# A change to a kernel

A Trainium2 kernel in Tile for eight cores. Each change is traced through the code before it is run; then its result is given, and at the end why.

## The inputs

From the reference program:

~~~python
D_MODEL = 1024
BATCH = 1
SEQ = 1024
DEPTH = 1
DN_HEADS = 8
DN_DK = 128
DN_DV = 128
DN_CONV = 4
DN_CHUNK = 64
DIL_GROUPS = ((128, 1), (512, 4), (2048, 16))
DIL_HEADS = 4
DIL_DH = 128
ATT_BLOCK = 128
NORM_EPS = 1e-6
N_DIL = len(DIL_GROUPS)
DN_QK_W = DN_HEADS * DN_DK
DN_V_W = DN_HEADS * DN_DV
DIL_W = DIL_HEADS * DIL_DH
PROJ_SIZES = (DN_QK_W, DN_QK_W, DN_V_W, DN_V_W, DN_HEADS, DN_HEADS,
              N_DIL * DIL_W, N_DIL * DIL_W, N_DIL * DIL_W, DIL_W, D_MODEL, D_MODEL)
PROJ_W = sum(PROJ_SIZES)
kernel_name = "hybrid_deltanet_dilated_alibi_block"
_drawn_inputs = setup_float32
def setup_float32(seed: int = 0) -> dict:
    key = jax.random.key(0)
    ks = jax.random.split(key, 12)
    f32 = jnp.float32
    x = jax.random.normal(ks[0], (BATCH, SEQ, D_MODEL), f32)
    norm_w = 1.0 + 0.01 * jax.random.normal(ks[1], (DEPTH, D_MODEL), f32)
    w_in = jax.random.normal(ks[2], (DEPTH, D_MODEL, PROJ_W), f32) * D_MODEL ** -0.5
    conv_w = jax.random.normal(ks[3], (DEPTH, DN_CONV, 2 * DN_QK_W + DN_V_W), f32) * DN_CONV ** -0.5
    a_log = jnp.log(jax.random.uniform(ks[4], (DEPTH, DN_HEADS), f32, 1.0, 16.0))
    dt = jnp.exp(jax.random.uniform(ks[5], (DEPTH, DN_HEADS), f32, np.log(1e-3), np.log(1e-1)))
    dt_bias = dt + jnp.log(-jnp.expm1(-dt))
    dn_norm_w = 1.0 + 0.01 * jax.random.normal(ks[6], (DEPTH, DN_DV), f32)
    w_o_dn = jax.random.normal(ks[7], (DEPTH, DN_V_W, D_MODEL), f32) * DN_V_W ** -0.5
    w_o_dil = jax.random.normal(ks[8], (DEPTH, DIL_W, D_MODEL), f32) * DIL_W ** -0.5
    w_out = jax.random.normal(ks[9], (DEPTH, D_MODEL, D_MODEL), f32) * D_MODEL ** -0.5
    final_norm_w = 1.0 + 0.01 * jax.random.normal(ks[10], (D_MODEL,), f32)
    return {"x": x, "norm_w": norm_w, "w_in": w_in, "conv_w": conv_w, "a_log": a_log,
            "dt_bias": dt_bias, "dn_norm_w": dn_norm_w, "w_o_dn": w_o_dn, "w_o_dil": w_o_dil,
            "w_out": w_out, "final_norm_w": final_norm_w}
def setup_float32(seed=0):
    import zlib
    import numpy as np
    out = dict(_drawn_inputs(seed))
    spreads = {}
    factors = {'norm_w': 8.0, 'dn_norm_w': 8.0, 'final_norm_w': 5.84}
    for name, (base, spread) in spreads.items():
        noise = np.random.default_rng([zlib.crc32(name.encode()), seed]).standard_normal(out[name].shape)
        drawn = base * np.exp(spread * noise) if base else spread * noise
        out[name] = __import__('jax').numpy.asarray(drawn.astype(out[name].dtype))
    for name, factor in factors.items():
        out[name] = (out[name] * factor).astype(out[name].dtype)
    return out
def setup_inputs():
    return {k: jnp.asarray(v).astype(jnp.bfloat16) for k, v in setup_float32(0).items()}
~~~

## The kernel

This version passes the check below. Parts that the changes do not touch are left out, as marked.

~~~python
import numpy as np
import concourse.bass as bass
from concourse import mybir
BF = mybir.dt.bfloat16
F32 = mybir.dt.float32
F16 = mybir.dt.float16
ACTF = mybir.ActivationFunctionType
ALU = mybir.AluOpType
AX = mybir.AxisListType
EPS = 1e-6
C_QA, C_KA, C_VA, C_ZA, C_BA = 0, 1024, 2048, 3072, 4096
C_QB, C_KB, C_VB, C_ZB, C_GA, C_GB = 4112, 5648, 7184, 8720, 9232, 10256
LEVELS = (2, 4, 8, 16, 32, 64)
def input_shard_spec():
    return {"x": (None, ("core_a", "core_b", "hbm"), None)}
def _tables():
    import ml_dtypes
    bf = ml_dtypes.bfloat16
    t = np.arange(128)
    ident = np.eye(128, dtype=np.float32)
    minc = (t[:, None] <= t[None, :]).astype(np.float32)
    msx = (t[:, None] > t[None, :]).astype(np.float32)
# ... lines 23 to 28 left out
    for b in (1,) + LEVELS:
        i, j = t[:, None], t[None, :]
        lv.append(((i // (2 * b) == j // (2 * b)) & ((i // b) % 2 == 1) & ((j // b) % 2 == 0)).astype(np.uint16))
    cols = [lv[0]]
    for b, m in zip(LEVELS, lv[1:]):
        odd = np.arange(128).reshape(-1, 2, b)[:, 1].reshape(-1)
        cols.append(np.tile(m.T[:, odd], (1, 4)))
    masks = np.concatenate(cols, axis=1).astype(np.uint16)
    BIG = 1e30
    L = np.arange(128)
    d0 = np.zeros((2, 2, 128, 1152), np.float32)
    for par in range(2):
        base = np.array([2 * a + p for p in (par, 1 - par) for a in range(2)])
        k0 = (base[:, None] + 4 * np.arange(128)[None, :]).reshape(-1)
        k1 = np.concatenate([k0 + 512, (base[:, None] + 4 * np.arange(96, 128)[None, :]).reshape(-1)])
        for a in range(2):
            r = par + 2 * a
            dA = (r + 4 * L)[:, None] - k0[None, :]
            dB = (r + 4 * L + 512)[:, None] - k1[None, :]
            d = np.concatenate([dA, dB], axis=1)
            d0[par, a] = np.where((d >= 0) & (d <= 128), d, BIG)
    def g1(lq, lk):
        d = lq[:, None] - lk[None, :]
        return np.where((d >= 0) & (d <= 128), d, BIG)
    def g2(lq, lk):
        d = lq[:, None] - lk[None, :]
        ok = (d >= 0) & (d % 4 == 0) & (d // 4 <= 128)
        return np.where(ok, d // 4, BIG)
# ... lines 57 to 65 left out
def kernel(tc, ins, outs):
# ... lines 67 to 70 left out
    sq_d = nc.inline_tensor(sq_np, "c_sq")
    sqf_d = nc.inline_tensor(sqf_np, "c_sqf")
    mk_d = nc.inline_tensor(mk_np, "c_mk")
    d0_d = nc.inline_tensor(d0_np, "c_d0")
    d12_d = nc.inline_tensor(d12_np, "c_d12")
    sl_d = nc.inline_tensor(slopes_np, "c_sl")
    pid = nc.partition_id()
    hd = nc.snap(pid // 2)
    par = nc.snap(pid % 2)
    NL = 1 + len(LEVELS)
    import contextlib
    es = contextlib.ExitStack()
    with es:
        const = es.enter_context(tc.sbuf_pool(name="const", bufs=1))
        big = es.enter_context(tc.sbuf_pool(name="big", bufs=1))
        wk = es.enter_context(tc.sbuf_pool(name="wk", bufs=2))
        sm = es.enter_context(tc.sbuf_pool(name="sm", bufs=3))
        psA = es.enter_context(tc.psum_pool(name="psA", bufs=2))
        psB = es.enter_context(tc.psum_pool(name="psB", bufs=3))
        psC = es.enter_context(tc.psum_pool(name="psC", bufs=3))
        def PA(shape, dt=F32):
            return psA.tile(shape, dt, name="pa", tag="pa")
        def PB(shape, dt=F32):
            return psB.tile(shape, dt, name="pb", tag="pb")
        def PC(shape, dt=F32):
            return psC.tile(shape, dt, name="pc", tag="pc")
        xs = const.tile([128, 1024], BF, name="xs")
        sq = const.tile([128, 640], BF, name="sq")
        sqf = const.tile([128, 256], F32, name="sqf")
        mk = const.tile([128, 128 + (NL - 1) * 256], mybir.dt.uint16, name="mk")
        nw8 = const.tile([8, 128], BF, name="nw8")
        def load_cols(t, col, ks=slice(0, 8), eng=nc.sync):
            eng.dma_start(out=t, in_=w_in.rearrange("(k p) c -> p k c", p=128)[:, ks, col])
        dnww = big.tile([128, 4, 8, 128], BF, name="dnww", tag="dnw")
        wk_a, wv_a, wq_a, wz_a = (dnww[:, i] for i in range(4))
        wba = const.tile([128, 8, 16], BF, name="wba")
        cw = const.tile([128, 3, 4], BF, name="cw")
        hp = const.tile([128, 2], BF, name="hp")
        dnw = const.tile([128, 1], BF, name="dnw_")
        warm = const.tile([128, 1], F32, name="warm")
        XH = 640
        nc.sync.dma_start(out=xs[:, 0:XH], in_=x[:, 0:XH])
        nc.sync.dma_start(out=xs[:, XH:1024], in_=x[:, XH:1024])
        nc.vector.memset(warm[:], 0.0)
        nc.scalar.activation(warm[:], warm[:], ACTF.Softplus)
        nc.sync.dma_start(out=sq[:, 0:256], in_=sq_d[:, 0:256])
        nc.sync.dma_start(out=nw8[:], in_=ins["norm_w"][0].rearrange("(k p) -> k p", p=128))
        load_cols(wba[:], slice(C_BA, C_BA + 16))
        pid_a = nc.scalar.partition_id()
        load_cols(wk_a, bass.ds(C_KA + pid_a * 128, 128), eng=nc.scalar)
        load_cols(wv_a[:, 0:4], bass.ds(C_VA + pid * 128, 128), slice(0, 4))
        def load_cw(i):
            nc.sync.dma_start(out=cw[:, i, :], in_=ins["conv_w"][0].rearrange("j c -> c j")[bass.ds(pid * 128 + i * 1024, 128), :])
        nc.sync.dma_start(out=hp[:, 0:1], in_=ins["a_log"][0:1, bass.ds(pid, 1)].to_broadcast([128, 1]))
        nc.sync.dma_start(out=hp[:, 1:2], in_=ins["dt_bias"][0:1, bass.ds(pid, 1)].to_broadcast([128, 1]))
        load_cw(1)
        attw = big.tile([128, 10, 8, 128], BF, name="attw", tag="attw")
        d0 = const.tile([128, 2, 1152], BF, name="d0")
        d12 = const.tile([128, 768], BF, name="d12")
        slope = const.tile([128, 3], F32, name="slope")
        def loads():
            nc.sync.dma_start(out=sq[:, 256:640], in_=sq_d[:, 256:640])
            nc.sync.dma_start(out=sqf[:], in_=sqf_d[:, :])
            load_cols(wv_a[:, 4:8], bass.ds(C_VA + pid * 128, 128), slice(4, 8))
            load_cw(2)
            load_cw(0)
            nc.sync.dma_start(out=dnw[:], in_=ins["dn_norm_w"].rearrange("o c -> c o"))
            nc.sync.dma_start(out=mk[:], in_=mk_d[:, :])
            load_cols(wq_a, bass.ds(C_QA + pid * 128, 128))
            load_cols(attw[:, 3], bass.ds(C_KB + hd * 128, 128))
            load_cols(attw[:, 6], bass.ds(C_VB + hd * 128, 128))
            load_cols(attw[:, 0], bass.ds(C_QB + hd * 128, 128))
            for g in (1, 2):
                load_cols(attw[:, 3 + g], bass.ds(C_KB + g * 512 + hd * 128, 128))
                load_cols(attw[:, g], bass.ds(C_QB + g * 512 + hd * 128, 128))
            for a in range(2):
                nc.sync.dma_start(out=d0[:, a, :], in_=d0_d[bass.ds(par, 1), a].rearrange("o p f -> (o p) f"))
            nc.sync.dma_start(out=d12[:], in_=d12_d[:, :])
            nc.sync.dma_start(out=slope[:], in_=sl_d[bass.ds(pid, 1)].rearrange("o p f -> (o p) f"))
            for g in (1, 2):
                load_cols(attw[:, 6 + g], bass.ds(C_VB + g * 512 + hd * 128, 128))
            load_cols(attw[:, 9], bass.ds(C_ZB + hd * 128, 128))
            load_cols(wz_a, bass.ds(C_ZA + pid * 128, 128))
        wqb, wkb, wvb, wzb = [attw[:, i] for i in range(3)], [attw[:, 3 + i] for i in range(3)], [attw[:, 6 + i] for i in range(3)], attw[:, 9]
        perm, ident, minc, msx, cmask = (sq[:, i * 128:(i + 1) * 128] for i in range(5))
        mincf, permTf = sqf[:, 0:128], sqf[:, 128:256]
        lvm = [mk[:, 0:128].unsqueeze(1).to_broadcast([128, 4, 128])] + [mk[:, 128 + i * 256:384 + i * 256] for i in range(NL - 1)]
        uk = wk.tile([128, 1032], BF, name="u", tag="u")
        uv = wk.tile([128, 1032], BF, name="u", tag="u")
        nc.gpsimd.memset(uk[:, 0:8], 0.0)
        nc.gpsimd.memset(uv[:, 0:8], 0.0)
        mh = const.tile([128, 16], F32, name="mh")
        nc.gpsimd.memset(mh[:], -0.5)
        wpow = const.tile([128, 1], F32, name="wpow")
        nc.gpsimd.memset(wpow[:], 1.0)
        nc.gpsimd.tensor_tensor(out=wpow[:], in0=wpow[:], in1=mh[:, 0:1], op=ALU.pow)
        ones = const.tile([128, 128], BF, name="ones")
        nc.gpsimd.memset(ones[:], 1.0)
        onesf = const.tile([128, 128], F32, name="onesf")
        nc.gpsimd.memset(onesf[:], 1.0)
        id16 = const.tile([128, 128], F16, name="id16")
        identb = ident.unsqueeze(1).to_broadcast([128, 4, 128])
        Tb = [big.tile([128, 4, 128], BF, name=f"Tb{hf}") for hf in range(2)]
        Qb = [[big.tile([128, 4, 128], BF, name=f"Qb{hf}_{i}") for i in range(NL - 1)] for hf in range(2)]
        def after(inst, prev):
            tc.add_manual_dep(inst.ins, prev.ins.name, mybir.DependencyInfo(mybir.DependencyClass.NoSync, mybir.DependencyReason.DATA), reason="order")
            return inst
        def rsqrt(dst, src, n):
            return nc.gpsimd.tensor_tensor(out=dst, in0=src, in1=mh[:, 0:n], op=ALU.pow)
        meR = big.tile([128, 1056], F16, name="me")
        hR = big.tile([128, 8, 1056], F16, name="hT", tag="hT")
        me = meR[:, 0:1024].rearrange("p (k t) -> p k t", k=8)
        hT = hR[:, :, 0:1024].rearrange("p r (k t) -> p r k t", k=8)
        def hs(k, hf):
            return hT[:, hf * 4:hf * 4 + 4, k, :]
        def v4(p):
            return p[:].rearrange("p (n t) -> p n t", n=4)
        nwf = const.tile([128, 8], F32, name="nwf")
        wz = const.tile([128, 512], BF, name="wz")
        nc.vector.memset(wz[:], 0.0)
        junkA = wk.tile([128, 1024], BF, name="junkA", tag="t2k")
        junkD = wk.tile([128, 1024], BF, name="junkD", tag="t2k")
        ss = const.tile([128, 3], F32, name="ss")
        rs = const.tile([128, 1], F32, name="rs")
        dgn = const.tile([128, 128], F16, name="dgn")
        def turn(j):
            pt = (PB if j % 2 == 0 else PC)([128, 2, 128])
            for k2 in range(2):
                k = 2 * j + k2
                nc.tensor.matmul(pt[:, k2, :], xs[:, k * 128:(k + 1) * 128], dgn[:], start=True, stop=True)
            return pt
        def evac(j, pt):
            if j % 2:
                for k2 in range(2):
                    k = 2 * j + k2
                    nc.scalar.activation(me[:, k, :], pt[:, k2, :], ACTF.Copy, scale=nwf[:, k:k + 1])
            else:
                nc.vector.tensor_tensor(out=me[:, 2 * j:2 * j + 2, :], in0=pt[:], in1=nwf[:, 2 * j:2 * j + 2].unsqueeze(2).to_broadcast([128, 2, 128]), op=ALU.mult)
        def idle(n, cols=512):
            for i in range(n):
                nc.tensor.matmul(pw[:, 0:cols], wz[:, 0:128], wz[:, 0:cols], start=True, stop=True)
        hpf = const.tile([128, 2], F32, name="hpf")
        ea = const.tile([128, 1], F32, name="ea")
        def conv(u, idx, dve=(), prev=None):
            acc = []
            last_i = None
            for hf in range(2):
                a = wk.tile([128, 512], F32, name="cacc", bufs=4)
                for i in range(4):
                    o = 5 + i + hf * 512
                    w = cwf[:, idx, i:i + 1]
                    if hf in dve:
                        if i == 0:
                            after(nc.vector.tensor_scalar(out=a[:], in0=u[:, o:o + 512], scalar1=w, scalar2=None, op0=ALU.mult), prev)
                        else:
                            nc.vector.scalar_tensor_tensor(out=a[:], in0=u[:, o:o + 512], scalar=w, in1=a[:], op0=ALU.mult, op1=ALU.add)
                        continue
                    m = a if i == 0 else wk.tile([128, 512], F32, name="cm", bufs=1)
                    last_i = nc.gpsimd.tensor_tensor(out=m[:], in0=u[:, o:o + 512], in1=w.to_broadcast([128, 512]), op=ALU.mult)
                    if i:
                        last_i = nc.gpsimd.tensor_tensor(out=a[:], in0=a[:], in1=m[:], op=ALU.add)
                acc.append(a)
            return acc, last_i
        def silu(acc, name, prev):
            s = big.tile([128, 1024], BF, name=f"s_{name}")
            for hf in range(2):
                th = wk.tile([128, 512], BF, name="th")
                after(nc.scalar.activation(th[:], acc[hf][:], ACTF.Tanh), prev[0])
                after(nc.vector.scalar_tensor_tensor(out=s[:, hf * 512:(hf + 1) * 512], in0=th[:], scalar=1.0, in1=acc[hf][:], op0=ALU.add, op1=ALU.mult), prev[1])
            return s
        def sumsq(s):
            s2 = wk.tile([128, 1024], BF, name="s2", tag="hx")
            p = PB([128, 8])
            for n in range(8):
                if n % 4 == 0:
                    nc.scalar.activation(s2[:, n * 128:n * 128 + 512], s[:, n * 128:n * 128 + 512], ACTF.Square)
                nc.tensor.matmul(p[:, n:n + 1], s2[:, n * 128:(n + 1) * 128], ones[:, 0:1], start=True, stop=True)
            return p
        def uview(u, hf):
            return u[:, 8 + hf * 512:520 + hf * 512].rearrange("p (n l c) -> p n l c", n=4, c=4)
        def cview(p):
            return p[:].rearrange("p (n c l) -> p n l c", n=4, c=4)
        kT = big.tile([128, 1024], BF, name="s_k")
        def kconv(hf):
            p = PA([128, 512])
            for i in range(4):
                o = 5 + i + hf * 512
                nc.tensor.matmul(p[:], dg[:, i, :], uk[:, o:o + 512], start=(i == 0), stop=(i == 3))
            return p, wk.tile([128, 512], BF, name="th")
        def ktanh(c):
            nc.scalar.activation(c[1][:], c[0][:], ACTF.Tanh)
        def ksilu(hf, p, th):
            nc.vector.scalar_tensor_tensor(out=kT[:, hf * 512:(hf + 1) * 512], in0=th[:], scalar=1.0, in1=p[:], op0=ALU.add, op1=ALU.mult)
        bap = const.tile([128, 2, 8], F32, name="bap")
        beta = const.tile([128, 8], F32, name="beta")
        sp = const.tile([128, 8], F32, name="sp")
        nea = const.tile([128, 1], F32, name="nea")
        spb = sp[:].unsqueeze(2).to_broadcast([128, 8, 128])
        msg = big.tile([128, 8, 128], BF, name="msg")
        gam = big.tile([128, 8, 128], BF, name="gam")
        s2 = wk.tile([128, 1024], BF, name="s2", tag="hx")
        ssk = const.tile([128, 8], F32, name="ssk")
        cc_ = const.tile([128, 8], F32, name="cc_")
        NN = big.tile([128, 8, 128], BF, name="NN")
        cwf = const.tile([128, 3, 4], F32, name="cwf")
        dg = const.tile([128, 4, 128], BF, name="dg")
        U = [None, None]
        fills = Tb + Qb[0] + Qb[1]
        def fill(n):
            for t_ in fills[:n]:
                nc.vector.tensor_copy(out=t_[:], in_=identb)
            del fills[:n]
        def gamma_mm(hf):
            sl = slice(hf * 4, hf * 4 + 4)
            p = PB([128, 4, 128])
            nc.tensor.matmul(p[:], minc, msg[:, sl, :], start=True, stop=True)
            return p
        def kscale(hf):
            sl = slice(hf * 4, hf * 4 + 4)
            p = PB([128, 4])
            for n in range(4):
                nc.tensor.matmul(p[:, n:n + 1], s2[:, hf * 512 + n * 128:hf * 512 + (n + 1) * 128], ones[:, 0:1], start=True, stop=True)
            nc.vector.tensor_scalar(out=ssk[:, sl], in0=p[:], scalar1=EPS, scalar2=None, op0=ALU.add)
            rk2 = sm.tile([128, 4], F32, name="rk2")
            nc.vector.reciprocal(rk2[:], ssk[:, sl])
            nc.vector.scalar_tensor_tensor(out=cc_[:, sl], in0=rk2[:], scalar=-1.0, in1=beta[:, sl], op0=ALU.mult, op1=ALU.mult)
        def kk(hf):
            p = PC([128, 4, 128])
            for c in range(4):
                ts = slice((hf * 4 + c) * 128, (hf * 4 + c + 1) * 128)
                nc.tensor.matmul(p[:, c, :], kT[:, ts], kT[:, ts], start=True, stop=True)
            return p
        def tbase(hf, p):
            for c in range(4):
                n = hf * 4 + c
                nc.vector.scalar_tensor_tensor(out=NN[:, n, :], in0=p[:, c, :], scalar=cc_[:, n:n + 1], in1=gam[:, n, :], op0=ALU.mult, op1=ALU.mult)
            nc.vector.copy_predicated(out=Tb[hf][:], mask=lvm[0], data=NN[:, hf * 4:hf * 4 + 4, :])
        def ubase(hf):
            p = PB([128, 4, 128], BF)
            for c in range(4):
                nc.tensor.transpose(p[:, c, :], Tb[hf][:, c, :], ident)
            u = big.tile([128, 4, 128], BF, name=f"U{hf}")
            nc.scalar.copy(u[:], p[:])
            U[hf] = u
        def half(ap, b, par_):
            return ap.rearrange("p c (k e b) -> p (c k) e b", e=2, b=b)[:, :, par_, :]
        def halfc(ap, c, b, par_):
            return ap[:, c, :].rearrange("p (k e b) -> p k e b", e=2, b=b)[:, :, par_, :]
        def level(i, hf, part):
            b = LEVELS[i - 1]
            t, u, q_ = Tb[hf], U[hf], Qb[hf][i - 1]
            sh = dict(k=64 // b, b=b)
            if part == 0:
                p = PB([128, 256])
                for c in range(4):
                    nc.tensor.matmul(p[:, c * 64:(c + 1) * 64].rearrange("p (k b) -> p k b", **sh), NN[:, hf * 4 + c, :], halfc(u, c, b, 1), start=True, stop=True)
                r_ = nc.vector.copy_predicated(out=half(q_[:], b, 1), mask=lvm[i].rearrange("p (k b) -> p k b", b=b), data=p[:].rearrange("p (k b) -> p k b", b=b))
                return r_
            p = PB([128, 256])
            for c in range(4):
                nc.tensor.matmul(p[:, c * 64:(c + 1) * 64].rearrange("p (k b) -> p k b", **sh), t[:, c, :], halfc(q_, c, b, 1), start=True, stop=True)
            tl_a = nc.scalar.copy(half(u[:], b, 1), p[:].rearrange("p (k b) -> p k b", b=b))
            if i < NL - 1:
                p = PB([128, 256])
                for c in range(4):
                    nc.tensor.matmul(p[:, c * 64:(c + 1) * 64].rearrange("p (k b) -> p k b", **sh), q_[:, c, :], halfc(t, c, b, 0), start=True, stop=True)
                if hf:
                    nc.vector.tensor_copy(out=half(t[:], b, 0), in_=p[:].rearrange("p (k b) -> p k b", b=b))
                else:
                    nc.scalar.copy(half(t[:], b, 0), p[:].rearrange("p (k b) -> p k b", b=b))
            return tl_a
        kb0 = big.tile([128, 2, 2, 256], F16, name="kb0")
        def kbproj(p, ks):
            for k in ks:
                nc.tensor.matmul(p[:], wkb[0][:, k, :], hTp[:, k].rearrange("p a l -> p (a l)"), start=(k == 0), stop=(k == 7))
        def proj(p, w, hf, ks):
            for k in ks:
                nc.tensor.matmul(v4(p), w[:, k, :], hs(k, hf), start=(k == 0), stop=(k == 7))
        hTp = big.tile([128, 8, 2, 256], F16, name="hTp")
        ET = mybir.EngineType
        syn = const.tile([1, 8, 16], BF, name="syn")
        RG = [list(range(8))]
        with tc.manual_schedule(engines={ET.PE, ET.Activation, ET.DVE, ET.Pool, ET.SP}):
            with tc.collective(replica_groups=RG, shared_outs=[hR[:]], sems=4) as cc:
                pw = psA.tile([128, 512], F32, name="pw", tag="pa")
                idle(7)
                nc.scalar.activation(junkA[:, 0:XH], xs[:, 0:XH], ACTF.Square, accum_out=ss[:, 0:1])
                nc.vector.scalar_tensor_tensor(out=junkD[:, XH:1024], in0=xs[:, XH:1024], scalar=1.0, in1=xs[:, XH:1024], op0=ALU.mult, op1=ALU.mult, accum_out=ss[:, 1:2])
                nc.vector.scalar_tensor_tensor(out=ss[:, 2:3], in0=ss[:, 0:1], scalar=1024 * EPS, in1=ss[:, 1:2], op0=ALU.add, op1=ALU.add)
                rsqrt(rs[:], ss[:, 2:3], 1)
                pn = PB([128, 8])
                nc.tensor.matmul(pn[:], nw8[:], ident[0:8, 0:8], start=True, stop=True)
                nc.vector.tensor_scalar(out=dgn[:], in0=perm, scalar1=rs[:], scalar2=None, op0=ALU.mult)
                nc.vector.tensor_scalar(out=nwf[:], in0=pn[:], scalar1=32.0, scalar2=None, op0=ALU.mult)
                idle(1)
                pt = [turn(j) for j in range(4)]
                for j in range(4):
                    evac(j, pt[j])
                idle(2)
                pba = PB([128, 16])
                for k in range(8):
                    nc.tensor.matmul(pba[:], me[:, k, :], wba[:, k, :], start=(k == 0), stop=(k == 7))
                nc.vector.tensor_copy(out=meR[:, 1024:1040], in_=pba[:])
                nc.vector.tensor_tensor(out=meR[:, 1040:1056], in0=pba[:], in1=meR[:, 1024:1040], op=ALU.subtract)
                idle(6)
                ends = [256, 512, 768, 1056]
                for j in range(4):
                    cs = slice(256 * j, ends[j])
                    cc.remote_dma_broadcast_einops(hR[:, :, cs], meR[:, cs], remote_sem=cc.sems[j], repeat="R p f -> S p R f")
                nc.gpsimd.tensor_copy(out=sq[:, 256:257], in_=rs[:])
                loads()
                nc.gpsimd.tensor_copy(out=id16[:], in_=ident)
                for j in range(4):
                    cc.wait_inc(cc.sems[j], 16, acquire=[hR[:, :, 256 * j:ends[j]]])
            for k in range(8):
                last_htp = nc.gpsimd.tensor_copy(out=hTp[:, k].rearrange("p a (n l) -> p n a l", n=8), in_=hT[:, :, k, :].rearrange("p n (a q l) -> p q n a l", a=2, q=2)[:, bass.ds(par, 1)].rearrange("p q n a l -> p (q n) a l"))
                if k == 5:
                    for i in range(2):
                        nc.gpsimd.tensor_tensor(out=bap[:, i], in0=hR[:, :, 1024:1040][:, :, bass.ds(pid + 8 * i, 1)].rearrange("p r o -> p (r o)"), in1=hR[:, :, 1040:1056][:, :, bass.ds(pid + 8 * i, 1)].rearrange("p r o -> p (r o)"), op=ALU.add)
            for i in (2, 0):
                nc.gpsimd.tensor_scalar(out=cwf[:, i, :], in0=cw[:, i, :], scalar1=0.5, scalar2=None, op0=ALU.mult)
            nc.gpsimd.tensor_copy(out=syn[:, 0, :], in_=hTp[0:1, 7, 0, 0:16])
            fill(14)
            nc.vector.tensor_copy(out=hpf[:], in_=hp[:])
            nc.vector.tensor_scalar(out=cwf[:, 1, :], in0=cw[:, 1, :], scalar1=0.5, scalar2=None, op0=ALU.mult)
            for i in range(4):
                nc.vector.tensor_scalar(out=dg[:, i, :], in0=ident, scalar1=cwf[:, 1, i:i + 1], scalar2=None, op0=ALU.mult)
            pk = [PA([128, 512]) for hf in range(2)]
            pv_ = [PC([128, 512]) for hf in range(2)]
            for j in range(2):
                for w, pp in ((wk_a, pk), (wv_a, pv_)):
                    for hf in range(2):
                        proj(pp[hf], w, hf, range(2 * j, 2 * j + 2))
            proj(pk[0], wk_a, 0, range(4, 8))
            proj(pk[1], wk_a, 1, range(4, 8))
            nc.scalar.activation(sp[:], bap[:, 1], ACTF.Softplus, bias=hpf[:, 1:2])
            nc.scalar.activation(ea[:], hpf[:, 0:1], ACTF.Exp)
            pbe = PB([128, 8])
            nc.tensor.matmul(pbe[:], permTf, bap[:, 0], start=True, stop=True)
            def msk(hf):
                nc.vector.tensor_tensor(out=msg[:, hf * 4:hf * 4 + 4, :], in0=msx.unsqueeze(1).to_broadcast([128, 4, 128]), in1=spb[:, hf * 4:hf * 4 + 4, :], op=ALU.mult)
            nc.vector.tensor_copy(out=uview(uk, 0), in_=cview(pk[0]))
            msk(0)
            msk(1)
            nc.scalar.copy(uview(uk, 1), cview(pk[1]))
            nc.vector.tensor_scalar(out=nea[:], in0=ea[:], scalar1=-1.0, scalar2=None, op0=ALU.mult)
            c0 = kconv(0)
            g0 = gamma_mm(0)
            g1 = gamma_mm(1)
            c1 = (wk.tile([128, 512], F32, name="cacc", bufs=4), wk.tile([128, 512], BF, name="th"))
            def tap(i):
                w, u_ = cwf[:, 1, i:i + 1], uk[:, 517 + i:1029 + i]
                if i == 0:
                    nc.vector.tensor_scalar(out=c1[0][:], in0=u_, scalar1=w, scalar2=None, op0=ALU.mult)
                else:
                    nc.vector.scalar_tensor_tensor(out=c1[0][:], in0=u_, scalar=w, in1=c1[0][:], op0=ALU.mult, op1=ALU.add)
            nc.scalar.activation(beta[:], pbe[:], ACTF.Tanh, scale=0.5)
            ktanh(c0)
            nc.scalar.activation(gam[:, 0:4, :], g0[:], ACTF.Exp, scale=nea[:])
            nc.vector.tensor_scalar(out=beta[:], in0=beta[:], scalar1=0.5, scalar2=0.5, op0=ALU.mult, op1=ALU.add)
            tap(0)
            tap(1)
            ksilu(0, *c0)
            tap(2)
            tap(3)
            nc.scalar.activation(s2[:, 0:512], kT[:, 0:512], ACTF.Square)
            proj(pv_[0], wv_a, 0, range(4, 8))
            proj(pv_[1], wv_a, 1, range(4, 6))
# ... lines 439 to 444 left out
            nc.scalar.copy(uview(uv, 1), cview(pv_[1]))
            nc.scalar.activation(gam[:, 4:8, :], g1[:], ACTF.Exp, scale=nea[:])
            pq = [PA([128, 512]) for hf in range(2)]
            ksilu(1, *c1)
            tbase(0, kk0)
            nc.scalar.activation(s2[:, 512:1024], kT[:, 512:1024], ACTF.Square)
            proj(pq[0], wq_a, 0, range(8))
            proj(pq[1], wq_a, 1, range(0, 1))
# ... lines 453 to 458 left out
            uq = wk.tile([128, 1032], BF, name="u", tag="u")
            nc.gpsimd.memset(uq[:, 0:8], 0.0)
            nc.scalar.copy(uview(uq, 0), cview(pq[0]))
            proj(pq[1], wq_a, 1, range(4, 7))
# ... lines 463 to 479 left out
            nc.scalar.copy(kb0[:, 0].rearrange("p a l -> p (a l)"), pkb[:])
        last_t = [None, None]
        done = {(1, 0, 0), (1, 0, 1), (2, 0, 0), (2, 0, 1), (1, 1, 0), (1, 1, 1), (3, 0, 0), (2, 1, 0)}
        for i in range(1, NL):
# ... lines 484 to 487 left out
        vb0 = big.tile([128, 2, 4, 128], BF, name="vb0")
# ... lines 489 to 493 left out
        rk = const.tile([128, 8], F32, name="rk")
        rsqrt(rk[:], ssk[:], 8)
        br = const.tile([128, 8], F32, name="br")
        after(nc.vector.tensor_tensor(out=br[:], in0=beta[:], in1=rk[:], op=ALU.mult), last_t[0])
# ... lines 498 to 501 left out
        gcl = const.tile([128, 16], F32, name="gcl")
        nc.vector.tensor_copy(out=gcl[:], in_=pg[:])
        ee = const.tile([128, 24], F32, name="ee")
        nc.scalar.activation(ee[:, 0:16], gcl[:], ACTF.Exp, scale=nea[:])
        gd = const.tile([128, 8], F32, name="gd")
        nc.vector.tensor_tensor(out=gd[:], in0=gcl[:, 8:16], in1=gcl[:, 0:8], op=ALU.subtract)
        nc.scalar.activation(ee[:, 16:24], gd[:], ACTF.Exp, scale=nea[:])
        ce = const.tile([128, 8], F32, name="ce")
        nc.vector.tensor_tensor(out=ce[:], in0=cc_[:], in1=ee[:, 0:8], op=ALU.mult)
        kw = big.tile([128, 8, 128], BF, name="kw")
        kd = big.tile([128, 8, 128], BF, name="kd")
# ... lines 513 to 518 left out
        vb = big.tile([128, 8, 128], BF, name="vb", tag="msg")
# ... lines 520 to 523 left out
        wT = big.tile([128, 8, 128], BF, name="wT", tag="gam")
        uu, mx_ = [], []
        last_wn = []
        for hf in range(2):
            wn = big.tile([128, 4, 128], BF, name=f"wn{hf}", tag=f"Qb{hf}_0")
# ... lines 529 to 532 left out
            u_ = big.tile([128, 4, 128], BF, name=f"uu{hf}", tag=f"Qb{hf}_2")
# ... lines 534 to 538 left out
            m_ = big.tile([128, 4, 128], BF, name=f"mx{hf}", tag=f"Qb{hf}_1")
# ... lines 540 to 549 left out
        Sb = [big.tile([128, 4, 128], BF, name=f"Sb{hf}", tag=f"Qb{hf}_3") for hf in range(2)]
        S32 = None
        for n in range(7):
            pS = PB([128, 128])
            nc.tensor.matmul(pS[:], kd[:, n, :], uu[n // 4][:, n % 4, :], start=True, stop=(n == 0))
            S_n = Sb[(n + 1) // 4][:, (n + 1) % 4, :]
            S32_n = wk.tile([128, 128], F32, name="S32")
# ... lines 557 to 559 left out
            else:
                nc.tensor.matmul(pS[:], mx_[n // 4][:, n % 4, :], Sb[n // 4][:, n % 4, :], start=False, stop=True)
                last_s = nc.vector.scalar_tensor_tensor(out=S_n, in0=S32[:], scalar=ee[:, 8 + n:9 + n], in1=pS[:], op0=ALU.mult, op1=ALU.add)
                if n < 6:
                    nc.vector.scalar_tensor_tensor(out=S32_n[:], in0=S32[:], scalar=ee[:, 8 + n:9 + n], in1=pS[:], op0=ALU.mult, op1=ALU.add)
            S32 = S32_n
        mg = big.tile([128, 8, 128], BF, name="mg")
        last_mg = after(nc.gpsimd.tensor_tensor(out=mg[:], in0=minc.unsqueeze(1).to_broadcast([128, 8, 128]), in1=spb, op=ALU.mult), last_v)
        from concourse.libnrt import PhysicalAddress, get_dma_mask_from_physical, logical_to_physical_core_id
        RG = [list(range(8))]
# ... lines 570 to 582 left out
        vx = big.tile([128, 128], BF, name="vx")
# ... lines 584 to 587 left out
        wg = [big.tile([128, 8, 1024], BF, name="wga", tag="wga"), big.tile([128, 8, 1024], BF, name="wgb", tag="wgb")]
        fnw = const.tile([128, 1024], BF, name="fnw")
        for t in (wg[1][0:1, 0::4, 0:1], wg[0][0:1, 0::4, 0:1], fnw[0:1, 0:2]):
            nc.gpsimd.tensor_copy(out=t, in_=vb0[0:1, 1, 0, 0:2] if len(t.shape) == 2 else vb0[0:1, 1, 0, 0:2].unsqueeze(2))
        for i in (1, 0):
            for k in range(0, 8, 4):
# ... lines 594 to 596 left out
        for g_ in range(3):
# ... lines 598 to 600 left out
            t = big.tile([128, 2, 256], F16, name=f"qb{g_}")
            nc.scalar.activation(t[:].rearrange("p a l -> p (a l)"), p[:], ACTF.Copy, scale=128 ** -0.5)
            qb.append(t)
            if g_ == 0:
                t = kb0
            else:
# ... lines 607 to 609 left out
                t = big.tile([128, 2, 256], F16, name=f"kb{g_}")
                nc.scalar.copy(t[:].rearrange("p a l -> p (a l)"), p[:])
            kb.append(t)
        gamT = big.tile([128, 8, 128], BF, name="gamT", tag="NN")
        for hf in range(2):
            sl = slice(hf * 4, hf * 4 + 4)
            p = PC([128, 4, 128])
            after(nc.tensor.matmul(p[:], msx, mg[:, sl, :], start=True, stop=True), last_t[0])
            nc.scalar.activation(gamT[:, sl, :], p[:], ACTF.Exp, scale=nea[:])
        qT = big.tile([128, 1024], BF, name="s_q")
        for hf in range(2):
            sl = slice(hf * 512, hf * 512 + 512)
            th = wk.tile([128, 512], BF, name="thq", tag="thq")
            after(nc.scalar.activation(th[:], qa[hf][:], ACTF.Tanh), last_wn[1])
            if hf:
                nc.vector.scalar_tensor_tensor(out=qT[:, sl], in0=th[:], scalar=1.0, in1=qa[hf][:], op0=ALU.add, op1=ALU.mult)
            else:
                nc.gpsimd.tensor_tensor(out=th[:], in0=th[:], in1=qa[hf][:], op=ALU.mult)
                nc.gpsimd.tensor_tensor(out=qT[:, sl], in0=th[:], in1=qa[hf][:], op=ALU.add)
        for hf in range(2):
            sl = slice(hf * 4, hf * 4 + 4)
            after(nc.gpsimd.tensor_tensor(out=gamT[:, sl, :], in0=gamT[:, sl, :], in1=cmask.unsqueeze(1).to_broadcast([128, 4, 128]), op=ALU.mult), last_q)
        def scores(a, B):
            q0, q1, q2 = (qb[i][:, a, B * 128:(B + 1) * 128] for i in range(3))
            n0, nk = (512, 128) if B == 0 else (640, 256)
            W = n0 + 2 * nk
            s = wk.tile([128, 1152], F32, name="s")
# ... lines 637 to 643 left out
            for qq, kk, dd, off, wd, g_ in pieces:
                p = PC([128, 512])
                po = p[:, 0:wd]
                nc.tensor.matmul(po.rearrange("p (b l) -> p b l", b=4) if g_ == 0 else po, qq, kk, start=True, stop=True)
                nc.vector.scalar_tensor_tensor(out=s[:, off:off + wd], in0=dd, scalar=slope[:, g_:g_ + 1], in1=p[:, 0:wd], op0=ALU.mult, op1=ALU.add)
            nm = sm.tile([128, 1], F32, name="nm")
            nc.vector.tensor_reduce(out=nm[:], in_=s[:, 0:W], axis=AX.X, op=ALU.max, negate=True)
            pr = wk.tile([128, 1152], F16, name="pr", tag="hx")
            den = sm.tile([128, 1], F32, name="den")
            nc.scalar.activation(pr[:, 0:W], s[:, 0:W], ACTF.Exp, bias=nm[:], accum_out=den[:])
            rd = sm.tile([128, 1], F32, name="rd")
            nc.vector.reciprocal(rd[:], den[:])
            return W, n0, nk, pr, rd
        def values():
            for g_ in (1, 2):
# ... lines 659 to 662 left out
                t = big.tile([128, 4, 128], BF, name=f"vb{g_}")
                nc.scalar.copy(out=t[:], in_=p[:])
                vv.append(t)
            zb = big.tile([128, 4, 128], BF, name="zb")
# ... lines 667 to 670 left out
            th = wk.tile([128, 4, 128], BF, name="th")
            nc.scalar.activation(th[:], p[:], ACTF.Tanh, scale=0.5)
            nc.vector.scalar_tensor_tensor(out=zb[:], in0=th[:], scalar=1.0, in1=p[:], op0=ALU.add, op1=ALU.mult)
            return zb
        obS = big.tile([128, 8, 2, 32], BF, name="obS")
        def attend(a, B, st):
            W, n0, nk, pr, rd = st
            nb = W // 128
            pT = wk.tile([128, 9, 128], F16, name="pT", tag="t2k")
# ... lines 680 to 693 left out
            ob = sm.tile([128, 128], BF, name="ob")
            nc.vector.scalar_tensor_tensor(out=ob[:], in0=po[:], scalar=rd[:], in1=zb[:, a * 2 + B, :], op0=ALU.mult, op1=ALU.mult)
            pt = PC([128, 128], BF)
            nc.tensor.transpose(pt[:], ob[:], ident)
            nc.scalar.activation(obS[:, 4 * B:4 * B + 4, a, :], pt[:].rearrange("p (s l) -> p s l", s=4), ACTF.Copy, scale=0.5)
        st0 = scores(0, 0)
        pq2 = sumsq(qT)
        qe = const.tile([128, 8], F32, name="qe")
        nc.vector.tensor_scalar(out=qe[:], in0=pq2[:], scalar1=EPS, scalar2=EPS * 128, op0=ALU.add, op1=ALU.mult)
        aq = big.tile([128, 8, 128], BF, name="aq")
        for hf in range(2):
# ... lines 705 to 709 left out
            if hf:
                aq1 = wk.tile([128, 4, 128], BF, name="aq1", tag="thq")
                nc.scalar.copy(aq1[:], p2[:])
                nc.gpsimd.tensor_tensor(out=aq[:, sl, :], in0=aq1[:], in1=gamT[:, sl, :], op=ALU.mult)
            else:
                nc.vector.tensor_tensor(out=aq[:, sl, :], in0=p2[:], in1=gamT[:, sl, :], op=ALU.mult)
        st1 = scores(0, 1)
        zb = values()
        qS = big.tile([128, 8, 128], BF, name="eg")
        for hf in range(2):
# ... lines 720 to 725 left out
            else:
                for c in range(1, 4):
                    nc.scalar.activation(qS[:, c, :], p[:, c, :], ACTF.Copy, scale=ee[:, c:c + 1])
        vns = []
        for hf in range(2):
# ... lines 731 to 734 left out
            vn = big.tile([128, 4, 128], BF, name=f"vn{hf}", tag=f"Qb{hf}_4")
            nc.vector.tensor_tensor(out=vn[:, c0:4, :], in0=pvn[:, c0:4, :], in1=uu[hf][:, c0:4, :], op=ALU.add)
            vns.append(vn)
        attend(0, 0, st0)
        st2 = scores(1, 0)
        zT = big.tile([128, 1024], BF, name="zT")
        for hf in range(2):
            p = PA([128, 512])
            proj(p, wz_a, hf, range(8))
            th = wk.tile([128, 512], BF, name="th")
            nc.scalar.activation(th[:], p[:], ACTF.Tanh, scale=0.5)
            nc.vector.scalar_tensor_tensor(out=zT[:, hf * 512:hf * 512 + 512], in0=th[:], scalar=1.0, in1=p[:], op0=ALU.add, op1=ALU.mult)
        dnwf = const.tile([128, 1], F32, name="dnwf")
        after(nc.vector.tensor_scalar(out=dnwf[:], in0=dnw[:], scalar1=0.5, scalar2=None, op0=ALU.mult), last)
        oaT = big.tile([128, 8, 128], BF, name="oaT", tag="eg")
        def outs1(hf):
# ... lines 751 to 757 left out
            oS = big.tile([128, 4, 128], F32, name=f"oS{hf}", tag=("s_v", "kw")[hf])
            if c0:
                nc.scalar.copy(oS[:, 0, :], po[:, 0, :])
            nc.vector.tensor_tensor(out=oS[:, c0:4, :], in0=po[:, c0:4, :], in1=qS[:, hf * 4 + c0:hf * 4 + 4, :], op=ALU.add)
            po = oS
            so = sm.tile([128, 4], F32, name="so")
            for c in range(4):
                junk2 = sm.tile([128, 128], BF, name="junk2")
                nc.scalar.activation(junk2[:], po[:, c, :], ACTF.Square, accum_out=so[:, c:c + 1])
            mo = sm.tile([128, 4], F32, name="mo")
            nc.vector.scalar_tensor_tensor(out=mo[:], in0=so[:], scalar=1.0 / 128, in1=qe[:, sl], op0=ALU.mult, op1=ALU.add)
            ro = sm.tile([128, 4], F32, name="ro")
            rsqrt(ro[:], mo[:], 4)
            return po, ro
        def outs2(hf, po, ro):
            sl = slice(hf * 4, hf * 4 + 4)
            og = wk.tile([128, 4, 128], BF, name="og", tag="th")
            nc.vector.tensor_tensor(out=og[:], in0=po[:], in1=ro[:].unsqueeze(2).to_broadcast([128, 4, 128]), op=ALU.mult)
            pt = PB([128, 4, 128])
            for c in range(4):
                nc.tensor.matmul(pt[:, c, :], og[:, c, :], perm, start=True, stop=True)
            nc.vector.scalar_tensor_tensor(out=oaT[:, sl, :].rearrange("p n t -> p (n t)"), in0=pt[:].rearrange("p n t -> p (n t)"), scalar=dnwf[:],
                                           in1=zT[:, hf * 512:(hf + 1) * 512], op0=ALU.mult, op1=ALU.mult)
# ... lines 781 to 788 left out
        RG = [list(range(8))]
        oaG = big.tile([128, 8, 128], BF, name="oaG", tag="s_k")
        tile_mesh_alltoall_device(tc, oaG[:], oaT[:], replica_groups=RG)
        attend(1, 1, st3)
        obG = big.tile([128, 8, 64], BF, name="obG")
        tile_mesh_alltoall_device(tc, obG[:], obS[:].rearrange("p s a l -> p s (a l)"), replica_groups=RG)
        wod = big.tile([128, 8, 1024], BF, name="wod", tag="attw")
        nc.sync.dma_start(out=wod[:], in_=ins["w_o_dn"][0].rearrange("(k p) c -> p k c", p=128))
        wol = big.tile([128, 4, 1024], BF, name="wol", tag="dnw")
        nc.sync.dma_start(out=wol[:], in_=ins["w_o_dil"][0].rearrange("(k p) c -> p k c", p=128))
        wou = big.tile([128, 8, 1024], BF, name="wou", tag="hT")
        nc.sync.dma_start(out=wou[:], in_=ins["w_out"][0].rearrange("(k p) c -> p k c", p=128))
        tg = big.tile([128, 16, 128], BF, name="tg", tag="tg")
        for q4 in range(4):
            p = PA([128, 4, 128])
            for c in range(4):
                cb = q4 * 4 + c
                for k in range(8):
                    nc.tensor.matmul(p[:, c, :], wg[cb // 8][:, k, cb % 8 * 128:(cb % 8 + 1) * 128], me[:, k, :].rearrange("p (c l) -> p l c", c=4), start=(k == 0), stop=(k == 7))
            last_tg = nc.scalar.activation(tg[:, q4 * 4:q4 * 4 + 4, :], p[:], ACTF.Tanh, scale=0.5)
        after(nc.scalar.activation(warm[:], onesf[:, 0:1], ACTF.Sqrt), last_tg)
        ev = big.tile([128, 8, 1024], BF, name="ev", tag="wgb")
        for r in range(1, 8):
            nc.gpsimd.memset(ev[:, r, :], 0.0)
        mT = big.tile([128, 8, 128], BF, name="mT", tag="s_q")
        last_b = None
        for q2_ in range(2):
            sl = slice(q2_ * 4, q2_ * 4 + 4)
            pa_ = PA([128, 4, 128])
            for c in range(4):
                cb = q2_ * 4 + c
                for k in range(8):
                    mm = nc.tensor.matmul(pa_[:, c, :].rearrange("p (l c) -> p l c", c=4), wod[:, k, cb * 128:(cb + 1) * 128], oaG[:, k, :].rearrange("p (c l) -> p l c", c=4), start=(k == 0), stop=(k == 7))
                    if last_b is not None:
                        after(mm, last_b)
            m2 = wk.tile([128, 4, 128], F32, name="m2", tag="s")
            nc.vector.scalar_tensor_tensor(out=m2[:], in0=tg[:, sl, :], scalar=1.0, in1=pa_[:], op0=ALU.add, op1=ALU.mult)
            pb_ = PC([128, 4, 128])
            for c in range(4):
# ... lines 828 to 831 left out
            m1 = wk.tile([128, 4, 128], F32, name="m1", tag="t2k")
            nc.vector.scalar_tensor_tensor(out=m1[:], in0=tg[:, 8 + q2_ * 4:12 + q2_ * 4, :], scalar=1.0, in1=pb_[:], op0=ALU.add, op1=ALU.mult)
            nc.vector.tensor_tensor(out=mT[:, sl, :], in0=m1[:], in1=m2[:], op=ALU.add)
        xr = big.tile([128, 1024], F32, name="xr", tag="tg")
        xf = big.tile([128, 1024], F32, name="xf", tag="hTp")
        ssx = const.tile([128, 4], F32, name="ssx")
# ... lines 838 to 843 left out
        sx = sm.tile([128, 3], F32, name="sx")
        for q4, c in enumerate(cs):
            last_xr = nc.vector.scalar_tensor_tensor(out=xr[:, c], in0=pw4[q4][:], scalar=0.5, in1=xs[:, c], op0=ALU.mult, op1=ALU.add)
            n = c.stop - c.start
            if q4 == 3:
                junkD = wk.tile([128, 128], BF, name="junk3", tag="th")
                last_xr = after(nc.vector.scalar_tensor_tensor(out=junkD[:], in0=xr[:, c], scalar=1.0 / 1024, in1=xr[:, c], op0=ALU.mult, op1=ALU.mult, accum_out=ssx[:, 3:4]), last_xr)
            else:
                junk = wk.tile([128, 384], BF, name="junk", tag="t2k")
                nc.scalar.activation(junk[:, 0:n], xr[:, c], ACTF.Square, scale=1.0 / 32, accum_out=ssx[:, q4:q4 + 1])
        last_b = after(nc.vector.scalar_tensor_tensor(out=sx[:, 0:1], in0=ssx[:, 0:1], scalar=EPS, in1=ssx[:, 1:2], op0=ALU.add, op1=ALU.add), last_xr)
        last_b = after(nc.vector.tensor_tensor(out=sx[:, 1:2], in0=sx[:, 0:1], in1=ssx[:, 3:4], op=ALU.add), last_b)
        for q4 in range(4):
            c = cs[q4]
            eng = nc.gpsimd if q4 < 2 else nc.vector
            i_ = eng.tensor_tensor(out=xf[:, c], in0=xr[:, c], in1=fnw[:, c], op=ALU.mult)
            if q4 >= 2:
                last_b = after(i_, last_b)
        rx = sm.tile([128, 1], F32, name="rx")
        nc.scalar.activation(sx[:, 2:3], ssx[:, 2:3], ACTF.Sqrt, bias=sx[:, 1:2])
        after(nc.vector.reciprocal(rx[:], sx[:, 2:3]), last_b)
        y = big.tile([128, 1024], BF, name="y")
        YH = 320
        for c in (slice(0, YH), slice(YH, 2 * YH)):
            nc.vector.tensor_scalar(out=y[:, c], in0=xf[:, c], scalar1=rx[:], scalar2=None, op0=ALU.mult)
        nc.scalar.activation(y[:, 2 * YH:1024], xf[:, 2 * YH:1024], ACTF.Copy, scale=rx[:])
        from concourse.libnrt import PhysicalAddress, get_dma_mask_from_physical, logical_to_physical_core_id
        halves = (slice(0, YH), slice(YH, 1024))
        def parts(r):
            if r == 1:
                return zip(halves, (1, 0))
            if r == 7:
                return zip((slice(0, 2 * YH), slice(2 * YH, 1024)), (7, 8))
            return ((slice(0, 1024), r),)
# ... lines 878 to 898 left out
~~~

## The check

Each version is built for the chip and then run in the instruction-level simulator with its race detector on. The run must end, and the outputs must be finite and agree with the reference within bounds. A version can fail by a data race, a semaphore race, a deadlock, NaN or inf, wrong values, a read of memory that it has not written, or a refusal by the build. The simulator fills memory that was never written with NaN and refuses most reads of bytes that still belong to an earlier tile. Tile gives a tile its slot at its first write; tiles of one tag take their slots in the order in which the code first writes them, while other ready work may be reordered; a deadlock over slots is found when the kernel is built. The race detector takes semaphore waits and drains, with what follows from them, as order. Queue order serves between TensorE's matmuls and transposes, except in the row-tile case below; on another engine it does not order a compute instruction's write after an earlier compute instruction's read, whatever the distance. It also counts as data races, when nothing orders them, two engines on one PSUM bank and 32-partition quadrant, reads included; two matmuls from different row tiles of one tiling mode into one bank and quadrant; and two Pool instructions in which different Q7 cores both read or both write the same 16 partitions, the cores being counted from each operand's start partition. A wait on an engine's compute instruction covers its earlier compute instructions. Most reads of SBUF or PSUM bytes last written under another tensor's name are refused, padding included.

## Change 1, to the kernel above

~~~diff
--- before.py
+++ after.py
@@ -356,8 +356,8 @@
                 idle(7)
                 nc.scalar.activation(junkA[:, 0:XH], xs[:, 0:XH], ACTF.Square, accum_out=ss[:, 0:1])
                 nc.vector.scalar_tensor_tensor(out=junkD[:, XH:1024], in0=xs[:, XH:1024], scalar=1.0, in1=xs[:, XH:1024], op0=ALU.mult, op1=ALU.mult, accum_out=ss[:, 1:2])
-                nc.vector.scalar_tensor_tensor(out=ss[:, 2:3], in0=ss[:, 0:1], scalar=1024 * EPS, in1=ss[:, 1:2], op0=ALU.add, op1=ALU.add)
-                rsqrt(rs[:], ss[:, 2:3], 1)
+                nc.vector.tensor_scalar(out=ss[:, 2:3], in0=ss[:, 1:2], scalar1=1024 * EPS, scalar2=None, op0=ALU.add)
+                nc.gpsimd.tensor_scalar(out=rs[:], in0=ss[:, 0:1], scalar1=ss[:, 2:3], scalar2=-0.5, op0=ALU.add, op1=ALU.pow)
                 pn = PB([128, 8])
                 nc.tensor.matmul(pn[:], nw8[:], ident[0:8, 0:8], start=True, stop=True)
                 nc.vector.tensor_scalar(out=dgn[:], in0=perm, scalar1=rs[:], scalar2=None, op0=ALU.mult)
~~~

### Trace

1. The diff has one hunk, two replaced lines.
 - The DVE `scalar_tensor_tensor` that formed `ss[:, 2:3]` from columns 0 and 1 becomes a DVE `tensor_scalar` reading only `ss[:, 1:2]`, adding `1024 * EPS`.
 - The call `rsqrt(rs[:], ss[:, 2:3], 1)`, a Pool `tensor_tensor` pow against `mh[:, 0:1]`, becomes a Pool `tensor_scalar` with `in0=ss[:, 0:1]`, `scalar1=ss[:, 2:3]`, `scalar2=-0.5`, ops add then pow.
 - Touched memory: `ss` (const, F32 [128, 3]), `rs` (const, F32 [128, 1]), and a lost read of `mh`. No PSUM bank, pool tag, tile or explicit semaphore changes.

2. Arithmetic. Call a the ScalarE sum over columns 0 to 639 and d the DVE sum over columns 640 to 1023.
 - Before: column 2 = (a + 0.001024) + d, then `rs` = column 2 to the power -0.5.
 - After: column 2 = d + 0.001024, then `rs` = (a + column 2) to the power -0.5. Here op0 takes in0 and scalar1, and op1 takes that result and scalar2.
 - Is the operand order of pow reversed? No reverse flag is given, so base and exponent are as stated. With `x` from a unit normal the base is near 1024 and `rs` near 1/32, which `nwf` scaled by 32.0 restores. The reordered fp32 sum differs only by rounding, far below the F16 rounding of `dgn`. Epsilon is added exactly once.

3. Who writes each operand first?
 - `ss[:, 0:1]` comes from `accum_out=ss[:, 0:1]` of the Square ACTIVATE.
 - `ss[:, 1:2]` comes from `accum_out=ss[:, 1:2]` of the DVE op in front.
 - `ss[:, 2:3]` comes from the new DVE line.
 All three are under the name `ss` and before the reads in program order. No unwritten byte is read.

4. Same-engine order on DVE. The new `tensor_scalar` reads an accumulator output of the instruction directly before it. The Trainium skill (VectorE: DVE Perf Modes) warns that the drain does not make such a read safe without a semaphore. Does that bite? The tile framework tracks read-after-write on each tile and generates the wait; `manual_schedule` fixes engine order and the kernel writes no waits of its own for these tiles. The old line read the same `ss[:, 1:2]` in the same position, as a tensor input, and the new one also takes it as a tensor input. The dependency is tracked the same way.

5. Cross-engine order on Pool. The Pool instruction now depends on two engines, ScalarE for column 0 and DVE for column 2. Could the direct ScalarE dependency be missed, since DVE no longer waits for ScalarE here? It is a read of a tile region with a recorded writer, and the per-processor clock of Pool has not observed that ScalarE tick, so a wait is emitted. A pointer scalar is an operand like in0 and is tracked too; `dgn` already relies on this with `scalar1=rs[:]` written by Pool.

6. What rested on the removed DVE wait on ScalarE? The next DVE line, `dgn`, reads `rs`, whose writer on Pool itself waited for ScalarE and DVE. `nwf` reads `pn` from TensorE. Later reuse of `junkA` under tag `t2k` comes from its own access history, not from this line. Nothing printed afterwards reads or rewrites `ss`. No write after read is left open.

7. Is the new Pool operation legal? Both tensors lie in SBUF, so Pool's lack of PSUM access does not matter. All operands are F32 and start at partition 0; column offsets 0 and 8 bytes are 4-byte aligned. One pointer scalar and one immediate are mixed; the skill allows a scalar as immediate or [P, 1] for the Vector engine, and for Pool the Trainium skill does not say. Pool already runs `tensor_scalar` with an immediate in `cwf`, and pow as `tensor_tensor`. The pointer form with pow as second op is new on Pool, and remains a small build risk.

8. Pool core ownership. Each core serves its own 16 partitions of a 128-partition operand, so core k reads and writes partitions 16k to 16k+15 here as in the neighbours: the `mh`, `wpow`, `ones` work before and `tensor_copy(out=sq[:, 256:257], in_=rs[:])` after. Start partitions are all 0, so no two cores share a partition. The copy's read of `rs` is tracked as before.

9. Deadlock. Chain: ScalarE Square and DVE sum, DVE add, Pool pow, DVE `dgn`, TensorE `turn`. Neither the Square nor the DVE add waits for Pool's result. No cycle is formed, and no slot allotment changes in the hunk.

10. Weighing. No data, order or value fault follows from the lines. The riskiest new access is Pool's direct read of ScalarE's `ss[:, 0:1]`, closed by the tracked dependency from the Square line's `accum_out`. The leftover doubt is the builder's acceptance of the Pool form in step 7. The forecast is a pass.

Verdict before the run: it passes the check (chance of passing: 90 in 100).

### Result

The version was refused by the build.

~~~text
AssertionError: tensor_scalar on nc.gpsimd: op0=add and op1=pow must each be one of bypass, add, subtract, mult, max, min, is_equal, is_gt, is_ge, is_le, is_lt, the Pool engine's TENSOR_SCALAR op set (neuron-cc: NCC_IXCG966 "Instruction engine check failed (Pool)"; a bit-vector op pair is a Vector-engine-only form there, NCC_IBIR766). not_equal and the bit-vector ops run on nc.vector.tensor_scalar; divide, pow, mod and abs_max on neither engine's tensor_scalar
~~~

## Why change 1 failed

Another version passed the same check. Against the failing version:

~~~diff
--- before.py
+++ after.py
@@ -112,7 +112,7 @@
         nc.sync.dma_start(out=xs[:, 0:XH], in_=x[:, 0:XH])
         nc.sync.dma_start(out=xs[:, XH:1024], in_=x[:, XH:1024])
         nc.vector.memset(warm[:], 0.0)
-        nc.scalar.activation(warm[:], warm[:], ACTF.Softplus)
+        nc.scalar.activation(warm[:], warm[:], ACTF.Sqrt)
         nc.sync.dma_start(out=sq[:, 0:256], in_=sq_d[:, 0:256])
         nc.sync.dma_start(out=nw8[:], in_=ins["norm_w"][0].rearrange("(k p) -> k p", p=128))
         load_cols(wba[:], slice(C_BA, C_BA + 16))
@@ -357,7 +357,8 @@
                 nc.scalar.activation(junkA[:, 0:XH], xs[:, 0:XH], ACTF.Square, accum_out=ss[:, 0:1])
                 nc.vector.scalar_tensor_tensor(out=junkD[:, XH:1024], in0=xs[:, XH:1024], scalar=1.0, in1=xs[:, XH:1024], op0=ALU.mult, op1=ALU.mult, accum_out=ss[:, 1:2])
                 nc.vector.tensor_scalar(out=ss[:, 2:3], in0=ss[:, 1:2], scalar1=1024 * EPS, scalar2=None, op0=ALU.add)
-                nc.gpsimd.tensor_scalar(out=rs[:], in0=ss[:, 0:1], scalar1=ss[:, 2:3], scalar2=-0.5, op0=ALU.add, op1=ALU.pow)
+                nc.scalar.activation(warm[:], ss[:, 0:1], ACTF.Sqrt, bias=ss[:, 2:3])
+                nc.vector.reciprocal(rs[:], warm[:])
                 pn = PB([128, 8])
                 nc.tensor.matmul(pn[:], nw8[:], ident[0:8, 0:8], start=True, stop=True)
                 nc.vector.tensor_scalar(out=dgn[:], in0=perm, scalar1=rs[:], scalar2=None, op0=ALU.mult)
@@ -366,6 +367,7 @@
                 pt = [turn(j) for j in range(4)]
                 for j in range(4):
                     evac(j, pt[j])
+                nc.scalar.activation(warm[:], ss[:, 0:1], ACTF.Softplus)
                 idle(2)
                 pba = PB([128, 16])
                 for k in range(8):
~~~

The build stops at the added line `nc.gpsimd.tensor_scalar(out=rs[:], in0=ss[:, 0:1], scalar1=ss[:, 2:3], scalar2=-0.5, op0=ALU.add, op1=ALU.pow)`. The rule comes from the message: on the Pool engine, each op of a `tensor_scalar` must be in a fixed set of arithmetic and comparison ops. `add` is in it and `pow` is not, and the message adds that pow runs on neither engine's `tensor_scalar`. The message names the op pair, not the pointer scalar, so the operand form is not what it objects to. The replaced code took the power another way: `rsqrt` issues `nc.gpsimd.tensor_tensor(out=dst, in0=src, in1=mh[:, 0:n], op=ALU.pow)`, with the exponent -0.5 held in the tile `mh`. That is a different instruction form, which the passing kernel builds.

The repair removes the refused line and forms the same value with `nc.scalar.activation(warm[:], ss[:, 0:1], ACTF.Sqrt, bias=ss[:, 2:3])` and `nc.vector.reciprocal(rs[:], warm[:])`. The square root of a plus (d + 0.001024), inverted, is the same quantity, so this is a cure and not a silencing of the check. The early warm-up on `Sqrt` and the later `Softplus` activation on `warm` likely only move activation table loads; the refusal does not depend on them.

On a chip. The build refuses this version, so no program exists and nothing reaches a chip.

The trace in hindsight. Step 7 went wrong. It reached the right place and called "the pointer form with pow as second op" new on Pool, then left it as "a small build risk". It supported legality with two facts that do not combine: Pool runs `tensor_scalar` with mult in `cwf`, and runs pow as `tensor_tensor`. An op accepted in one instruction form was taken as evidence for another form. The question about the pointer scalar also drew attention away from the op.

The printed code gave a strong hint. `rsqrt` needs a constant tile filled by `nc.gpsimd.memset(mh[:], -0.5)` just to supply an exponent, and `wpow` uses the same form. Every pow printed in the kernel before the change is a `tensor_tensor`, and no `tensor_scalar` printed there on either engine uses pow, although an immediate -0.5 would have made `mh` needless. That detour suggests the immediate form is not available; the exact op set stands only in the message. Step 2 treated the new op pair as executable arithmetic, which its value check could not establish.

To carry over. When a change moves an ALU op such as pow from `tensor_tensor` to a Pool `tensor_scalar`, check op0 and op1 against the op set of that instruction on that engine; acceptance of the op in another form does not carry over.
